# A change to a kernel

A Trainium2 kernel in Tile for eight cores. Each change is traced through the code before it is run; then its result is given, and at the end why.

## The inputs

From the reference program:

~~~python
D_MODEL = 2048
BATCH = 1
SEQ = 512
DEPTH = 1
CHUNK = 64
Q_BLOCK = 128
EPS = 1e-6
ROPE_THETA = 10000.0
M_HEADS = 4
M_DV = D_MODEL // 2 // M_HEADS
M_DQK = M_DV // 2
M_CONV = 4
GATE_CAP = 15.0
M_WIDTH = M_HEADS * M_DV
A_HEADS = 8
A_DH = D_MODEL // 2 // A_HEADS // 2
A_DV = 2 * A_DH
A_WIDTH = A_HEADS * A_DV
D_FF = -(-8 * D_MODEL // (3 * 256)) * 256
N_MQK = M_HEADS * M_DQK
IN_SIZES = (N_MQK, N_MQK, M_WIDTH, M_WIDTH, M_HEADS, M_HEADS,
            2 * A_HEADS * A_DH, 2 * A_HEADS * A_DH, A_WIDTH)
N_IN = sum(IN_SIZES)
kernel_name = "hybrid_mlstm_diffattn_block"
_drawn_inputs = setup_float32
def setup_float32(seed: int = 0) -> dict:
    key = jax.random.key(0)
    ks = jax.random.split(key, 20)
    f32 = jnp.float32
    def nrm(k, shape, s):
        return s * jax.random.normal(k, shape, f32)
    return {
        "x": nrm(ks[0], (BATCH, SEQ, D_MODEL), 1.0),
        "norm1_g": 1.0 + nrm(ks[1], (DEPTH, D_MODEL), 0.02),
        "w_in": nrm(ks[2], (DEPTH, D_MODEL, N_IN), D_MODEL ** -0.5),
        "conv_w": nrm(ks[3], (DEPTH, M_CONV, 2 * N_MQK), M_CONV ** -0.5),
        "conv_b": nrm(ks[4], (DEPTH, 2 * N_MQK), 0.02),
        "b_igate": nrm(ks[5], (DEPTH, M_HEADS), 0.1),
        "b_fgate": jnp.linspace(3.0, 6.0, M_HEADS, dtype=f32)[None, :] + nrm(ks[6], (DEPTH, M_HEADS), 0.1),
        "mnorm_g": 1.0 + nrm(ks[7], (DEPTH, M_HEADS, M_DV), 0.02),
        "lambda_q1": nrm(ks[8], (DEPTH, A_DH), 0.1),
        "lambda_k1": nrm(ks[9], (DEPTH, A_DH), 0.1),
        "lambda_q2": nrm(ks[10], (DEPTH, A_DH), 0.1),
        "lambda_k2": nrm(ks[11], (DEPTH, A_DH), 0.1),
        "subln_g": 1.0 + nrm(ks[12], (DEPTH, A_DV), 0.02),
        "w_out": nrm(ks[13], (DEPTH, M_WIDTH + A_WIDTH, D_MODEL), (M_WIDTH + A_WIDTH) ** -0.5),
        "norm2_g": 1.0 + nrm(ks[14], (DEPTH, D_MODEL), 0.02),
        "w_gate": nrm(ks[15], (DEPTH, D_MODEL, D_FF), D_MODEL ** -0.5),
        "w_up": nrm(ks[16], (DEPTH, D_MODEL, D_FF), D_MODEL ** -0.5),
        "w_down": nrm(ks[17], (DEPTH, D_FF, D_MODEL), D_FF ** -0.5),
        "final_g": 1.0 + nrm(ks[18], (D_MODEL,), 0.02),
    }
def setup_float32(seed=0):
    import zlib
    import numpy as np
    out = dict(_drawn_inputs(seed))
    spreads = {}
    factors = {'conv_b': 8.0,
     'b_igate': 64.0,
     'mnorm_g': 89.601,
     'lambda_k1': 8.0,
     'lambda_q2': 8.0,
     'subln_g': 65.441,
     'norm2_g': 12.471,
     'final_g': 22.878}
    for name, (base, spread) in spreads.items():
        noise = np.random.default_rng([zlib.crc32(name.encode()), seed]).standard_normal(out[name].shape)
        drawn = base * np.exp(spread * noise) if base else spread * noise
        out[name] = __import__('jax').numpy.asarray(drawn.astype(out[name].dtype))
    for name, factor in factors.items():
        out[name] = (out[name] * factor).astype(out[name].dtype)
    return out
def setup_inputs():
    return {k: jnp.asarray(v).astype(jnp.bfloat16) for k, v in setup_float32(0).items()}
~~~

## The kernel

This version passes the check below. Parts that the changes do not touch are left out, as marked.

~~~python
import math
import ml_dtypes
import numpy as np
import concourse.bass as bass
from concourse import mybir
ACT = mybir.ActivationFunctionType
ALU = mybir.AluOpType
BF = mybir.dt.bfloat16
F32 = mybir.dt.float32
AX = mybir.AxisListType
EPS = 1e-6
def input_shard_spec():
    eight = ("core_a", "core_b", "hbm")
    return {
        "x": (None, None, eight),
        "norm1_g": (None, eight),
        "norm2_g": (None, eight),
        "conv_w": (None, None, ("hbm", "core_a", "core_b")),
        "conv_b": (None, ("hbm", "core_a", "core_b")),
        "mnorm_g": (None, ("core_a", "core_b"), "hbm"),
        "final_g": (eight,),
        "w_out": (None, None, eight),
# ... lines 23 to 48 left out
def _const_f32():
    s = np.arange(128)[:, None]
    t = np.arange(128)[None, :]
    mask = np.where(s <= t, 0.0, -1e30).astype(np.float32)
    ident = np.eye(128, dtype=np.float32)
    return np.concatenate([ident, mask], axis=1)
def kernel(tc, ins, outs):
    nc = tc.nc
    G = [list(range(8))]
    PE, DVE, SC, POOL, SP = nc.tensor, nc.vector, nc.scalar, nc.gpsimd, nc.sync
# ... lines 59 to 64 left out
    cf_d = nc.inline_tensor(_const_f32(), name="cf32")
    with tc.sbuf_pool(name="keep", bufs=1) as keep:
        ident_t = keep.tile([128, 128], BF, name="ident")
        cbf = keep.tile([128, 1408], BF, name="cbf_s")
        cf = keep.tile([128, 256], F32, name="cf_s")
        ident = ident_t[:]
        perm = cbf[:, 0:128]
        maskl = cbf[:, 128:256]
        maskr = cbf[:, 256:384]
        cos = cbf[:, 384:896]
        sin = cbf[:, 896:1408]
        identf = cf[:, 0:128]
        maskc = cf[:, 128:256]
        bufA = keep.tile([128, 12288], BF, tag="A", name="bufA")
        bufB = keep.tile([128, 12288], BF, tag="B", name="bufB")
        xT = bufB[:, 0:8192].rearrange("p (k t) -> p k t", k=16)
        wo = keep.tile([128, 16, 256], BF, name="wo")
        wg = keep.tile([128, 16, 768], BF, name="wg")
        catm = [keep.tile([128, 8, 256], BF, name=f"catm{h}") for h in range(2)]
        cata = [keep.tile([128, 8, 256], BF, name=f"cata{h}") for h in range(2)]
        xg = keep.tile([128, 2, 8, 2, 256], BF, name="xg")
        ss1g = keep.tile([128, 8, 36], F32, name="ss1g")
        ss2g = keep.tile([128, 2, 8, 2], F32, name="ss2g")
        hssg = keep.tile([128, 2, 8, 2], F32, name="hssg")
        onesf = keep.tile([128, 128], F32, name="onesf")
        onesb = keep.tile([128, 1], BF, name="onesb")
        mhalf = keep.tile([128, 4], F32, name="mhalf")
        gfb = keep.tile([128, 256], BF, name="gfb")
        vec1 = keep.tile([2, 128], BF, name="vec1")
        vec2 = keep.tile([32, 128], BF, name="vec2")
        v1T = keep.tile([128, 2], F32, name="v1T")
        vT = keep.tile([128, 32], F32, name="vT")
        x1b = keep.tile([128, 2, 512], BF, name="x1b")
        rs2bc = keep.tile([128, 512], F32, name="rs2bc")
        rs2h = keep.tile([128, 256], F32, name="rs2h")
        def rstd_from(ss, n, out_t, width, eps=EPS):
            DVE.tensor_scalar(out_t, ss, 1.0 / n, eps, ALU.mult, ALU.add)
            POOL.tensor_tensor(out_t, out_t, mhalf[:, 0:width], ALU.pow)
        def split(nat, name):
            hl = keep.tile([128, 2, 4], BF, name=name)
            DVE.tensor_copy(out=hl[:, 0, :], in_=nat[:])
            DVE.tensor_tensor(hl[:, 1, :], nat[:], hl[:, 0, :], ALU.subtract)
            return hl
        def row_mm(p, hl, t):
            for i in range(2):
                PE.matmul(p[:, t * 128:(t + 1) * 128], lhsT=hl[:, i, t:t + 1].to_broadcast([128, 128]), rhs=ident, start=(i == 0), stop=(i == 1))
        def bcast_cols(hl, p, dst):
            for t in range(4):
                row_mm(p, hl, t)
            SC.copy(dst, p[:])
        wgr = ins["w_gate"][0].rearrange("(k p) n -> p k n", p=128)
        wur = ins["w_up"][0].rearrange("(k p) n -> p k n", p=128)
        def gate_load(dst, after=None):
            if after is None:
                POOL.memset(dst, 0.0)
            else:
                POOL.tensor_copy(out=dst, in_=after)
        def load_cols(w, wr, lo, n, src, after=None):
            gate_load(w[0:1, 0:1, lo:lo + 1], after)
            SP.dma_start(out=w[:, :, lo:lo + n], in_=wr[:, :, src])
        with (
            tc.sbuf_pool(name="early", bufs=1) as ea,
            tc.psum_pool(name="ps", bufs=1) as ps,
        ):
          qkx_t = bufA[:, 0:4096].rearrange("p (r t) -> p r t", r=8)
          with (
            tc.collective(
                replica_groups=G,
                shared_outs=[xT, ss1g[:], qkx_t, hssg[:], xg[:], ss2g[:]] + [c[:] for c in catm + cata],
                sems=16,
            ) as cc,
            tc.manual_schedule(),
        ):
            s_ss1, s_qk, s_t0, s_t1, *s_rest = cc.sems
            s_h, s_cm, s_ca, s_x, s_s2 = (s_rest[2 * i:2 * i + 2] for i in range(5))
            def acc(shape=(128, 512), dt=F32):
                return ps.tile(list(shape), dt, tag="acc", bufs=6, name="acc")
            def tp(shape, dt=BF):
                return ps.tile(list(shape), dt, tag="tp", bufs=2, name="tp")
            def scr():
                return ea.tile([128, 515], F32, tag="scr", bufs=6, name="scr")
            def b1():
                return ea.tile([128, 512], BF, tag="b1", bufs=8, name="b1")
            def bcast(dst, src, sem, pat="R p f -> S p R f"):
                inc = cc.remote_dma_broadcast_einops(dst, src, remote_sem=sem, repeat=pat)
                cc.wait_inc(sem, inc, acquire=[dst])
            wT = [b[:, 8192 + i * 2048:10240 + i * 2048].rearrange("p (k c) -> p k c", k=16) for b in (bufA, bufB) for i in range(2)]
            wN = ea.tile([128, 16, 256], BF, name="wN")
            wG = ea.tile([128, 2, 8], BF, name="wG")
            xo = bufA[:, 4096:5120].rearrange("p (t d) -> p t d", t=4)
            xoT = ea.tile([128, 2, 2, 256], F32, name="xoT")
            xog = ea.tile([128, 2, 2, 256], F32, name="xog")
# ... lines 157 to 170 left out
            lamr = ea.tile([1, 4, 64], BF, name="lamr")
# ... lines 172 to 174 left out
            gb = ea.tile([128, 2, 4], BF, name="gb")
# ... lines 176 to 184 left out
            onesq = ea.tile([128, 128], BF, name="onesq")
# ... lines 186 to 188 left out
            def warm_up(n):
                pw = tp([128, 512], F32)
                for i in range(n):
                    PE.matmul(pw[:], lhsT=warm[:, 0:128], rhs=warm[:], start=True, stop=True)
# ... lines 193 to 206 left out
            pay = ea.tile([128, 36], F32, name="pay")
# ... lines 208 to 233 left out
            red = ea.tile([128, 36], F32, name="red")
            DVE.tensor_reduce(red[:], ss1g[:].rearrange("p r f -> p f r"), AX.X, ALU.add)
            rs1 = ea.tile([128, 4], F32, name="rs1")
# ... lines 237 to 240 left out
            gA = ea.tile([128, 1], F32, name="gA")
            DVE.tensor_scalar(gA[:], vT[:, SG:SG + 1], 0.8, None, ALU.mult)
            gh = ea.tile([128, 1], F32, name="gh")
            DVE.tensor_scalar(gh[:], vT[:, MG:MG + 1], 0.5, None, ALU.mult)
            gbf = ea.tile([128, 2], F32, name="gbf")
            DVE.tensor_scalar(gbf[:], gb[:, :, bass.ds(head, 1)].rearrange("o j h -> o (j h)"), 1.0 / 15.0, None, ALU.mult)
            zcol = ea.tile([128, 1], BF, name="zcol")
            DVE.memset(zcol[:], 0.0)
            tri = ea.tile([128, 128], BF, name="tri")
            DVE.tensor_scalar(tri[:], maskc, 0.0, None, ALU.is_ge)
            vx = ea.tile([128, 4, 130], BF, name="vx")
# ... lines 252 to 255 left out
            lp = ea.tile([1, 2, 64], F32, name="lp")
            lr = lamr[:].rearrange("o (a b) d -> o a b d", b=2)
            DVE.tensor_tensor(lp[:], lr[:, :, 0, :], lr[:, :, 1, :], ALU.mult)
            ls = ea.tile([1, 2], F32, name="ls")
            DVE.tensor_reduce(ls[:], lp[:], AX.X, ALU.add)
            SC.activation(ls[:], ls[:], ACT.Exp)
            l1 = ea.tile([1, 1], F32, name="l1")
# ... lines 263 to 266 left out
            gsb = ea.tile([128, 2, 4], F32, name="gsb")
# ... lines 268 to 270 left out
            er = ea.tile([128, 4], F32, name="er")
            SC.activation(er[:], gsb[:, 1, :], ACT.Exp, scale=-15.0)
            SC.activation(er[:], er[:], ACT.Ln, bias=1.0)
            EO = list(range(0, 16, 2)) + list(range(1, 16, 2))
            def projT(p, i, lo=0, hi=16, tsl=slice(0, 512), between=(), nb=1, order=range(16)):
                between = list(between)
                for kk in range(lo, hi):
                    k = order[kk]
                    PE.matmul(p[:], lhsT=wT[i][:, k, :], rhs=xT[:, k, tsl], start=(kk == 0), stop=(kk == 15))
                    for f in between[:nb]:
                        f()
                    del between[:nb]
                assert not between
            rs1bc = ea.tile([128, 512], F32, name="rs1bc")
# ... lines 285 to 297 left out
            cosr = ea.tile([128, 512], BF, name="cosr")
            sinr = ea.tile([128, 512], BF, name="sinr")
            POOL.tensor_tensor(cosr[:], cos, rs1bc[:], ALU.mult)
            POOL.tensor_tensor(sinr[:], sin, rs1bc[:], ALU.mult)
            nF = ea.tile([128, 4], F32, name="nF")
            DVE.tensor_reduce(nF[:], pf[:].rearrange("p m c -> p c m"), AX.X, ALU.add)
            an0 = ea.tile([128, 4], F32, name="an0")
            DVE.scalar_tensor_tensor(an0[:], gsb[:, 0, :], 15.0, nF[:], ALU.mult, ALU.add)
            an = ea.tile([128, 4], F32, name="an")
# ... lines 307 to 329 left out
            SP.dma_start(out=wT[3], in_=w_in[:, :, bass.ds(pid * 128 + 2048, 128)])
            gate_load(wo[0:1, 0:1, 0:1])
            SP.dma_start(out=wo[:], in_=ins["w_out"][0].rearrange("(k p) n -> p k n", p=128))
            dM = scr()[:, 0:512].rearrange("p (t c) -> p t c", t=4)
            POOL.tensor_tensor(dM[:], identf.unsqueeze(1).to_broadcast([128, 4, 128]), Mr[:].rearrange("p (t c) -> p t c", t=4), ALU.mult)
            Dt = ea.tile([128, 4, 512], BF, name="Dt")
            def decay(b, lo, hi, src, **kw):
                SC.activation(Dt[:, b, lo:hi], src, ACT.Exp, bias=an[:, b:b + 1], **kw)
# ... lines 338 to 343 left out
            def perm_mm(raw):
                pr = acc()
                PE.matmul(pr[:], lhsT=perm, rhs=raw[:], start=True, stop=True)
                return pr
# ... lines 348 to 355 left out
            kr = ea.tile([128, 512], BF, name="kr")
            DVE.tensor_tensor(kr[:], t1[:], t2[:], ALU.add)
            av = ea.tile([128, 4, 128], BF, name="av")
            pn = {}
            def nat_mm(t, c):
                if c == 0:
                    pn[t] = acc((128, 256))
                for k in range(4 * c, 4 * c + 4):
                    PE.matmul(pn[t][:], lhsT=xT[:, k, t * 128:(t + 1) * 128], rhs=wN[:, k, :], start=(k == 0), stop=(k == 15))
            def nat_av(t):
                SC.activation(av[:, t, :], pn[t][:, 0:128], ACT.Copy, scale=rs1[:, t:t + 1])
            def nat_vx(t):
                DVE.tensor_scalar(vx[:, t, 0:128], pn[t][:, 128:256], rs1[:, t:t + 1], None, ALU.mult)
            rope = {}
            def rope_raw():
                rope["raw"] = rawq = b1()
                SC.activation(rawq[:], pq[:], ACT.Copy, scale=0.125)
            def rope_t1():
                rope["t1"] = t1 = b1()
                DVE.tensor_tensor(t1[:], rope["raw"][:], cosr[:], ALU.mult)
            def rope_mm():
                rope["p"] = perm_mm(rope["raw"])
            def rope_t2():
                rope["t2"] = t2 = b1()
                DVE.tensor_tensor(t2[:], rope["p"][:], sinr[:], ALU.mult)
            qr = ea.tile([128, 512], BF, name="qr")
            def rope_add():
                DVE.tensor_tensor(qr[:], rope["t1"][:], rope["t2"][:], ALU.add)
            nlam = ea.tile([128, 1], F32, name="nlam")
            def lam_mm():
                rope["l"] = pl = tp([128, 1], F32)
                PE.matmul(pl[:], lhsT=onesf[0:1, :], rhs=l1[:], start=True, stop=True)
            def lam_cp():
                DVE.tensor_copy(out=nlam[:], in_=rope["l"][:])
            emt = ea.tile([128, 4], F32, name="emt")
            Mc = ea.tile([128, 4], F32, name="Mc")
            def mc(h):
                hs = slice(2 * h, 2 * h + 2)
                DVE.tensor_reduce(Mc[:, hs], dM[:, hs, :], AX.X, ALU.add)
                DVE.tensor_tensor(emt[:, hs], nF[:, hs], Mc[:, hs], ALU.subtract)
            def emt_exp(h):
                hs = slice(2 * h, 2 * h + 2)
                SC.activation(emt[:, hs], emt[:, hs], ACT.Exp)
            haT = [ea.tile([128, 256], BF, name=f"haT{h}") for h in range(2)]
# ... lines 400 to 402 left out
            def a_score(i):
                o = at[i]
                n = o.n = 128 * (i + 1)
                o.s = [acc()[:, 0:n] for c in range(2)]
                o.mx = ea.tile([128, 2], F32, name=f"mx{i}")
                o.sm = ea.tile([128, 2], F32, name=f"sm{i}")
                o.rr = ea.tile([128, 2], F32, name=f"rr{i}")
                o.ep = ea.tile([128, 1], F32, name=f"ep{i}")
                o.so = ea.tile([128, 1], F32, name=f"so{i}")
                for c in range(2):
                    cs = slice(c * 64, (c + 1) * 64)
                    PE.matmul(o.s[c], lhsT=qr[cs, i * 128:(i + 1) * 128], rhs=kr[cs, 0:n], start=True, stop=False)
                    PE.matmul(o.s[c][:, n - 128:n], lhsT=maskl[cs, :], rhs=maskr[cs, :], start=False, stop=True)
            def a_max(i, c):
                o = at[i]
                DVE.tensor_reduce(o.mx[:, c:c + 1], o.s[c], AX.X, ALU.max, negate=True)
            def a_exp(i, c):
                o = at[i]
                if c == 1:
                    o.pp = ea.tile([128, 2, 512], BF, tag="pp", bufs=2, name="pp")
                SC.activation(o.pp[:, c, 0:o.n], o.s[c], ACT.Exp, bias=o.mx[:, c:c + 1], accum_out=o.sm[:, c:c + 1])
            def a_rec(i):
                o = at[i]
                DVE.reciprocal(o.rr[:, 0:1], o.sm[:, 1:2])
            def a_fac(i):
                o = at[i]
                DVE.tensor_scalar(o.rr[:, 0:1], o.rr[:, 0:1], o.sm[:, 0:1], nlam[:], ALU.mult, ALU.mult)
            def a_mix(i):
                o = at[i]
                o.aa = b1()
                DVE.scalar_tensor_tensor(o.aa[:, 0:o.n], o.pp[:, 1, 0:o.n], o.rr[:, 0:1], o.pp[:, 0, 0:o.n], ALU.mult, ALU.add)
            def a_eps(i):
                o = at[i]
                POOL.tensor_scalar(o.ep[:], o.sm[:, 0:1], o.sm[:, 0:1], EPS, ALU.mult, ALU.mult)
            def a_tr(i):
                o = at[i]
                o.pt = tp([128, 512])
                for b in range(i + 1):
                    PE.transpose(o.pt[:, b * 128:(b + 1) * 128], o.aa[:, b * 128:(b + 1) * 128], ident)
            def a_cp(i):
                o = at[i]
                o.aT = b1()
                SC.copy(o.aT[:, 0:o.n], o.pt[:, 0:o.n])
            def a_pv(i):
                o = at[i]
                o.po = tp([128, 128], F32)
                for b in range(i + 1):
                    PE.matmul(o.po[:], lhsT=o.aT[:, b * 128:(b + 1) * 128], rhs=av[:, b, :], start=(b == 0), stop=(b == i))
            def a_sq(i):
                o = at[i]
                j = ea.tile([128, 128], BF, tag="aj", bufs=2, name="aj")
                SC.activation(j[:], o.po[:], ACT.Square, accum_out=o.so[:])
            def a_rms(i):
                o = at[i]
                DVE.tensor_scalar(o.so[:], o.so[:], 1.0 / 128.0, o.ep[:], ALU.mult, ALU.add)
            def a_pow(i):
                o = at[i]
                POOL.tensor_tensor(o.so[:], o.so[:], mhalf[:, 0:1], ALU.pow)
            def a_on(i):
                o = at[i]
                o.on = ea.tile([128, 128], BF, tag="on", bufs=2, name="on")
                DVE.tensor_scalar(o.on[:], o.po[:], o.so[:], None, ALU.mult)
            def a_out(i):
                o = at[i]
                o.pq = tp([128, 128])
                PE.transpose(o.pq[:], o.on[:], ident)
            def a_ha(i):
                SC.activation(haT[i // 2][:, (i % 2) * 128:(i % 2 + 1) * 128], at[i].pq[:], ACT.Copy, scale=gA[:])
            def send_ca(h):
                bcast(cata[h][:], haT[h][:], s_ca[h])
            Pt = ea.tile([128, 4, 512], BF, name="Pt")
            mt = [Tile_() for h in range(2)]
            qk = ea.tile([128, 2, 512], BF, name="qk")
            def qk_copy():
                DVE.tensor_copy(out=qk[:], in_=qkx[:, bass.ds(head * 2, 2), :])
            pms = {}
            def m_score(h, b0):
                hi = h * 256 + 256
                p = pms[h, b0] = acc((128, 2, 256))
                for b in (b0, b0 + 1):
                    lo = max(h * 256, b * 128)
                    PE.matmul(p[:, b - b0, 0:hi - lo], lhsT=qk[:, 1, b * 128:(b + 1) * 128], rhs=qk[:, 0, lo:hi], start=True, stop=True)
            def m_p(h, b0):
                hi = h * 256 + 256
                p = pms[h, b0]
                for b in (b0, b0 + 1):
                    lo = max(h * 256, b * 128)
                    DVE.tensor_tensor(Pt[:, b, lo:hi], p[:, b - b0, 0:hi - lo], Dt[:, b, lo:hi], ALU.mult)
            def m_num(h):
                o = mt[h]
                o.num = num = acc((128, 2, 129))
                o.ssn = ea.tile([128, 2], F32, name=f"ssn{h}")
                o.dn = ea.tile([128, 2, 2], F32, name=f"dn{h}")
                o.hss = ea.tile([128, 2], F32, name=f"hss{h}")
                o.hr = ea.tile([128, 2], F32, name=f"hr{h}")
                for i in range(2):
                    t = 2 * h + i
                    for b in range(t + 1):
                        PE.matmul(num[:, i, :], lhsT=Pt[:, b, t * 128:(t + 1) * 128], rhs=vx[:, b, 0:129], start=(b == 0), stop=(b == t))
            def m_sq(h):
                o = mt[h]
                for i in range(2):
                    j = ea.tile([128, 128], BF, tag="hj", bufs=2, name="hj")
                    SC.activation(j[:], o.num[:, i, 0:128], ACT.Square, accum_out=o.ssn[:, i:i + 1])
            def m_den(h):
                o = mt[h]
                dn = o.dn
                den = o.num[:, :, 128:129].rearrange("p i o -> p (i o)")
                DVE.scalar_tensor_tensor(dn[:, 0, :], den, -1.0, emt[:, 2 * h:2 * h + 2], ALU.mult, ALU.max)
                DVE.tensor_tensor(dn[:, 0, :], dn[:, 0, :], den, ALU.max)
                DVE.reciprocal(dn[:, 1, :], dn[:, 0, :])
                DVE.tensor_tensor(dn[:, 0, :], dn[:, 1, :], dn[:, 1, :], ALU.mult)
            def m_hss(h):
                o = mt[h]
                DVE.tensor_tensor(o.hss[:], o.ssn[:], o.dn[:, 0, :], ALU.mult)
            def send_h(h):
                bcast(hssg[:, h], mt[h].hss[:], s_h[h])
            def og_mm(h, c):
                if c == 0:
                    mt[h].pmo = acc((128, 256))
                projT(mt[h].pmo, 3, 4 * c, 4 * c + 4, tsl=slice(h * 256, h * 256 + 256))
            def og_mul(h):
                mt[h].og = og = scr()[:, 0:256]
                DVE.tensor_tensor(og[:], mt[h].pmo[:], rs1bc[:, h * 256:h * 256 + 256], ALU.mult)
            def og_tanh(h):
                og = mt[h].og
                SC.activation(og[:], og[:], ACT.Tanh, scale=0.5)
            def og_fin(h):
                og = mt[h].og
                POOL.tensor_scalar(og[:], og[:], gh[:], gh[:], ALU.mult, ALU.add)
            def m_hr(h):
                hr = mt[h].hr
                DVE.tensor_tensor(hr[:], hssg[:, h, bass.ds(head * 2, 1), :], hssg[:, h, bass.ds(head * 2 + 1, 1), :], ALU.add)
                DVE.tensor_scalar(hr[:], hr[:], 1.0 / 256, EPS, ALU.mult, ALU.add)
            def m_pow(h):
                hr = mt[h].hr
                POOL.tensor_tensor(hr[:], hr[:], mhalf[:, 0:2], ALU.pow)
            def m_h2(h):
                o = mt[h]
                DVE.tensor_tensor(o.hr[:], o.hr[:], o.dn[:, 1, :], ALU.mult)
                o.h2 = ea.tile([128, 2, 128], BF, name=f"h2{h}")
                DVE.tensor_tensor(o.h2[:], o.num[:, :, 0:128], o.hr[:].unsqueeze(2).to_broadcast([128, 2, 128]), ALU.mult)
            def m_tr(h):
                o = mt[h]
                o.ph = tp([128, 256])
                for i in range(2):
                    PE.transpose(o.ph[:, i * 128:(i + 1) * 128], o.h2[:, i, :], ident)
            def m_hm(h):
                o = mt[h]
                o.hmT = ea.tile([128, 256], BF, name=f"hmT{h}")
                DVE.tensor_tensor(o.hmT[:], o.ph[:], o.og[:], ALU.mult)
            def send_cm(h):
                bcast(catm[h][:], mt[h].hmT[:], s_cm[h])
            ss2 = ea.tile([128, 2, 2], F32, name="ss2")
            wt = [Tile_() for h in range(2)]
            def w_mm(h, q, first):
                o = wt[h]
                if first and q == 0:
                    o.po = acc((128, 2, 256))
                src, c = (cata[h], 8) if first else (catm[h], 0)
                m = q // 2
                for k in range((q % 2) * 4, (q % 2) * 4 + 4):
                    PE.matmul(o.po[:, m, :], lhsT=wo[:, c + k, m * 128:(m + 1) * 128], rhs=src[:, k, :], start=(first and q == 0 and k == 0), stop=(not first and q == 3 and k == 7), skip_group_check=True)
            def w_ca(h, q):
                w_mm(h, q, True)
            def w_cm(h, q):
                w_mm(h, q, False)
            def w_x1g(h):
                o = wt[h]
                o.x1g = b1()[:].rearrange("p (m t) -> p m t", m=2)
                for m in range(2):
                    DVE.scalar_tensor_tensor(o.x1g[:, m, :], o.po[:, m, :], vT[:, G2 + m:G2 + m + 1], xog[:, h, m, :], ALU.mult, ALU.add)
            def send_x(h):
                bcast(xg[:, h], wt[h].x1g, s_x[h], "R p m t -> S p R m t")
            def w_x1(h):
                o = wt[h]
                o.x1 = scr()[:, 0:512].rearrange("p (m t) -> p m t", m=2)
                DVE.tensor_tensor(o.x1, o.po[:], xoT[:, h], ALU.add)
            def w_x1a(h):
                o = wt[h]
                x1 = o.x1
                o.sq = b1()[:].rearrange("p (m t) -> p m t", m=2)
                SC.activation(o.sq, x1, ACT.Square)
                SC.copy(x1b[:, :, h * 256:(h + 1) * 256], x1)
            def w_ss(h):
                wt[h].pss = pss = tp([128, 2], F32)
                for i in range(2):
                    for m in range(2):
                        PE.matmul(pss[:, i:i + 1], lhsT=wt[h].sq[:, m, i * 128:(i + 1) * 128], rhs=onesb[:], start=(m == 0), stop=(m == 1))
            def w_sse(h):
                DVE.tensor_copy(out=ss2[:, h, :], in_=wt[h].pss[:])
                bcast(ss2g[:, h], ss2[:, h, :], s_s2[h])
            pgu = []
            def gu(p, w, j, hs, lo=0, hi=16):
                n = 512 if hs == slice(0, 2) else 256
                o = p[:, 0:512] if n == 512 else p[:, hs.start * 256:hs.start * 256 + 256]
                for k in range(lo, hi):
                    rhs = xg[:, hs, k // 2, k % 2, :]
                    PE.matmul(o.rearrange("p (h t) -> p h t", h=n // 256), lhsT=w[:, k, j * 128:(j + 1) * 128], rhs=rhs, start=(k == 0), stop=(k == 15))
            def gu_half(h, q):
                g = q // 4
                if h == 0 and q % 4 == 0:
                    pgu.append(acc())
                gu(pgu[g], wuh["w"] if g % 2 else wg, g // 2, slice(h, h + 1), (q % 4) * 4, (q % 4) * 4 + 4)
            def gua(q):
                gu_half(0, q)
            def gub(q):
                gu_half(1, q)
            wuh = {}
            def ld_wg0():
                load_cols(wg, wgr, 0, 256, bass.ds(odd * 768, 256))
            def ld_wu0():
                wuh["w"] = keep.tile([128, 12288], BF, tag="A", name="wu")[:].rearrange("p (k c) -> p k c", k=16)
                load_cols(wuh["w"], wur, 0, 256, bass.ds(odd * 768, 256))
            def ld_wg1():
                load_cols(wg, wgr, 256, 256, bass.ds(odd * 768 + 256, 256))
            def ld_wu1():
                load_cols(wuh["w"], wur, 256, 256, bass.ds(odd * 768 + 256, 256))
            def ld_wg2():
                load_cols(wg, wgr, 512, 128, bass.ds(odd * 768 + 512, 128))
            def ld_wu2():
                load_cols(wuh["w"], wur, 512, 128, bass.ds(odd * 768 + 512, 128))
            lam_mm()
            lam_cp()
            mc(1)
            nat_mm(1,0)
            rope_raw()
            nat_mm(0,0)
            emt_exp(1)
            rope_t1()
            mc(0)
            rope_mm()
            nat_mm(0,1)
            rope_t2()
            emt_exp(0)
            nat_mm(3,0)
            rope_add()
            nat_mm(0,2)
            qk_copy()
            a_score(1)
            m_score(0,0)
            a_max(1,1)
            nat_mm(0,3)
            m_p(0,0)
            a_exp(1,1)
            nat_mm(1,1)
            a_max(1,0)
            nat_av(0)
            nat_mm(1,2)
            a_rec(1)
            nat_vx(0)
            a_exp(1,0)
            a_score(0)
            nat_mm(1,3)
            a_fac(1)
            a_eps(1)
            a_max(0,1)
            a_max(0,0)
            a_score(3)
            a_exp(0,1)
            a_mix(1)
            a_exp(0,0)
            a_rec(0)
            a_max(3,1)
            a_tr(1)
            nat_av(1)
            og_mm(0,0)
            a_eps(0)
            a_cp(1)
            ld_wg0()
            a_fac(0)
            a_exp(3,1)
            og_mm(0,1)
            nat_vx(1)
            a_mix(0)
            m_num(0)
            a_max(3,0)
            a_tr(0)
            a_pv(1)
            nat_mm(2,0)
            a_cp(0)
            m_den(0)
            m_sq(0)
            a_pv(0)
            og_mm(0,2)
            a_sq(1)
            m_hss(0)
            a_sq(0)
            a_rms(1)
            og_mm(0,3)
            a_exp(3,0)
            a_rms(0)
            a_pow(1)
            a_rec(3)
            nat_mm(3,1)
            a_pow(0)
            a_on(1)
            nat_mm(2,1)
            a_eps(3)
            a_on(0)
            a_out(1)
            og_mul(0)
            a_out(0)
            a_ha(1)
            a_score(2)
            a_fac(3)
            send_h(0)
            a_ha(0)
            m_score(1,0)
            og_tanh(0)
            m_hr(0)
            nat_mm(2,2)
            a_max(2,1)
            m_pow(0)
            send_ca(0)
            a_max(2,0)
            nat_mm(2,3)
            a_exp(2,1)
            og_fin(0)
            m_h2(0)
            nat_mm(3,2)
            nat_av(2)
            a_exp(2,0)
            nat_vx(2)
            m_tr(0)
            og_mm(1,0)
            m_hm(0)
            a_eps(2)
            w_ca(0,0)
            m_p(1,0)
            send_cm(0)
            w_ca(0,1)
            a_mix(3)
            ld_wu0()
            w_ca(0,2)
            a_rec(2)
            a_tr(3)
            a_fac(2)
            w_ca(0,3)
            a_mix(2)
            a_cp(3)
            w_cm(0,0)
            w_cm(0,1)
            w_cm(0,2)
            w_cm(0,3)
            m_score(1,2)
            w_x1g(0)
            a_tr(2)
            nat_mm(3,3)
            a_cp(2)
            m_p(1,2)
            nat_av(3)
            a_pv(2)
            send_x(0)
            nat_vx(3)
            a_pv(3)
            a_sq(2)
            w_x1(0)
            m_num(1)
            a_sq(3)
            a_rms(2)
            og_mm(1,1)
            a_rms(3)
            a_pow(2)
            m_den(1)
            m_sq(1)
            og_mm(1,2)
            w_x1a(0)
            a_pow(3)
            a_on(2)
            og_mm(1,3)
            m_hss(1)
            a_on(3)
            a_out(3)
            og_mul(1)
            send_h(1)
            a_out(2)
            gua(0)
            og_tanh(1)
            m_hr(1)
            a_ha(2)
            m_pow(1)
            gua(1)
            a_ha(3)
            gua(2)
            og_fin(1)
            m_h2(1)
            send_ca(1)
            gua(3)
            m_tr(1)
            gua(4)
            m_hm(1)
            gua(5)
            send_cm(1)
            w_ca(1,0)
            w_ca(1,1)
            w_ca(1,2)
            w_ca(1,3)
            ld_wg1()
            w_cm(1,0)
            w_cm(1,1)
            w_cm(1,2)
            w_cm(1,3)
            gua(6)
            w_x1g(1)
            gua(7)
            gua(8)
            w_x1(1)
            gua(9)
            w_x1a(1)
            send_x(1)
            gua(10)
            gua(11)
            gua(12)
            w_ss(1)
            ld_wu1()
            gua(13)
            w_sse(1)
            w_ss(0)
            gua(14)
            w_sse(0)
            gua(15)
            gub(0)
            gub(1)
            gub(2)
            ld_wg2()
            gub(3)
            gub(4)
            gub(5)
            gub(6)
            gub(7)
            gub(8)
            ld_wu2()
            gub(9)
            gub(10)
            gub(11)
            gub(12)
            gub(13)
            gub(14)
            gub(15)
            wu = wuh["w"]
            load_cols(wg, wgr, 640, 128, slice(640, 768))
            load_cols(wu, wur, 640, 128, slice(640, 768))
            rs2 = keep.tile([128, 4], F32, name="rs2")
            DVE.tensor_reduce(rs2[:].rearrange("p (h i) -> p h i", h=2), ss2g[:].rearrange("p h r i -> p h i r"), AX.X, ALU.add)
            rstd_from(rs2[:], 2048, rs2[:], 4)
            rs2hl = split(rs2, "rs2hl")
            pg2 = acc()
            gu(pg2, wg, 2, slice(0, 2), 0, 4)
# ... lines 852 to 855 left out
            for j in range(2):
                g = keep.tile([128, 512], F32, name=f"g{j}")
                DVE.tensor_tensor(g[:], pgu[2 * j][:], rs2bc[:], ALU.mult)
                u = keep.tile([128, 512], F32, name=f"u{j}")
                DVE.tensor_tensor(u[:], pgu[2 * j + 1][:], rs2bc[:], ALU.mult)
                g0.append((g, u))
            g2 = keep.tile([128, 512], F32, name="g2")
            DVE.tensor_tensor(g2[:], pg2[:], rs2bc[:], ALU.mult)
        with (
            tc.sbuf_pool(name="late", bufs=1, reuse_waits="tile") as la,
            tc.psum_pool(name="ps2", bufs=1, reuse_waits="tile") as ps2,
            tc.manual_schedule(),
        ):
            def acc(shape=(128, 512), dt=F32):
                return ps2.tile(list(shape), dt, tag="acc", bufs=8, name="acc")
            actg = [la.tile([128, 8, 512 if j < 5 else 256], BF, name=f"actg{j}") for j in range(6)]
            fing = [la.tile([128, 2, 8, 64], F32, name=f"fing{t}") for t in range(4)]
            fssg = [la.tile([128, 8, 2], F32, name=f"fssg{t}") for t in range(4)]
            gfs = la.tile([128, 256], F32, name="gfs")
            DVE.tensor_scalar(gfs[:], gfb[:], 2048.0 ** 0.5, None, ALU.mult)
            wd = keep.tile([128, 12288], BF, tag="B", name="wd")[:, 0:11264].rearrange("p (k c) -> p k c", k=44)
            wdr = ins["w_down"][0].rearrange("(k p) n -> p k n", p=128)
            with tc.collective(replica_groups=G, shared_outs=[a[:] for a in actg + fing + fssg], sems=15) as cc:
                sems = cc.sems
                def bcast(dst, src, sem, pat="R p f -> S p R f"):
                    inc = cc.remote_dma_broadcast_einops(dst, src, remote_sem=sem, repeat=pat)
                    cc.wait_inc(sem, inc, acquire=[dst])
                def finish_act(j, pg, pu, n, rbc):
# ... lines 884 to 894 left out
                    a = la.tile([128, n], BF, tag="a", bufs=2, name="a")
                    DVE.tensor_tensor(a[:], s[:], u[:], ALU.mult)
                    bcast(actg[j][:], a[:], sems[j])
                def load_wd(c):
                    k = c * 11
                    gate_load(wd[0:1, k:k + 1, 0:1])
                    SP.dma_start(out=wd[:, k:k + 11, :], in_=wdr[:, k:k + 11, :])
# ... lines 902 to 920 left out
                def down(t, js, shared, hs=None):
                    tsl = slice(t * 128, (t + 1) * 128)
                    cs = slice(0, 256) if hs is None else slice(hs * 128, hs * 128 + 128)
                    n = cs.stop - cs.start
                    if (t, hs) not in pd:
                        p = pd[t, hs] = acc((128, n))
                        for m in range(2) if hs is None else (hs,):
                            lo = m * 128 - cs.start
                            PE.matmul(p[:, lo:lo + 128], lhsT=x1b[:, m, tsl], rhs=ident, start=(lo == 0), stop=False, skip_group_check=True)
                    p = pd[t, hs]
                    for j in js:
                        for r in range(8):
                            PE.matmul(p[:], lhsT=actg[j][:, r, tsl], rhs=wd[:, (r // 2) * 11 + (r % 2) * 6 + j, cs], start=False, stop=False, skip_group_check=True)
                    if shared:
                        for q in range(4):
                            PE.matmul(p[:], lhsT=actg[5][:, 2 * q + t // 2, (t % 2) * 128:(t % 2 + 1) * 128], rhs=wd[:, q * 11 + 5, cs], start=False, stop=(q == 3), skip_group_check=True)
                fins = {}
                def fin_half(t, c, src):
                    if t not in fins:
                        fins[t] = (la.tile([128, 2, 64], F32, tag="fin", bufs=2, name="fin"), la.tile([128, 2], F32, tag="fss", bufs=2, name="fss"))
                    fin, fss = fins[t]
                    j = la.tile([128, 128], BF, tag="fj", bufs=2, name="fj")
                    SC.activation(j[:], src, ACT.Square, accum_out=fss[:, c:c + 1])
                    DVE.tensor_tensor(fin[:, c, :].bitcast(BF), src, gfs[:, c * 128:c * 128 + 128], ALU.mult)
                def send_ss(t):
                    bcast(fssg[t][:], fins[t][1][:], sems[10 + t])
                def fin_send(t):
                    for c in range(2):
                        fin_half(t, c, pd[t, None][:, c * 128:c * 128 + 128])
                    send_ss(t)
                    bcast(fing[t][:], fins[t][0][:], sems[6 + t], "R p c f -> S p c R f")
                def fin_store(t):
                    r = la.tile([128, 1], F32, tag="r", bufs=2, name="r")
                    j = la.tile([128, 16], F32, tag="j8", bufs=2, name="j8")
                    DVE.scalar_tensor_tensor(j[:], fssg[t][:].rearrange("p r c -> p (r c)"), 2048 * EPS / 16, onesf[:, 0:16], ALU.add, ALU.mult, accum_out=r[:])
                    POOL.tensor_tensor(r[:], r[:], mhalf[:, 0:1], ALU.pow)
                    ot = la.tile([128, 8, 256], BF, tag="ot", bufs=2, name="ot")
                    def scale(c, rs):
                        DVE.tensor_scalar(ot[:, rs, c * 128:c * 128 + 128], fing[t][:, c, rs, :].bitcast(BF), r[:], None, ALU.mult)
                    scale(0, slice(0, 8))
                    for h in range(2):
                        rs = slice(h * 4, h * 4 + 4)
                        scale(1, rs)
                        q = SC if (t == 3 and h == 1) else SP
                        q.dma_start(out=out[t * 128:(t + 1) * 128, h * 1024:(h + 1) * 1024].rearrange("p (r c) -> p r c", r=4), in_=ot[:, rs, :])
                down(0, range(4), False)
                down(1, range(4), False)
                down(0, (4,), True)
                fin_send(0)
                down(1, (4,), True)
                fin_send(1)
                down(2, range(5), True)
                fin_send(2)
                fin_store(0)
                down(3, range(5), True, 0)
                fin_store(1)
                fin_store(2)
                fin_half(3, 0, pd[3, 0][:])
                bcast(fing[3][:, 0], fins[3][0][:, 0, :], sems[9])
                down(3, range(5), True, 1)
                fin_half(3, 1, pd[3, 1][:])
                send_ss(3)
                bcast(fing[3][:, 1], fins[3][0][:, 1, :], sems[14])
                fin_store(3)
~~~

## The check

Each version is built for the chip and then run in the instruction-level simulator with its race detector on. The run must end, and the outputs must be finite and agree with the reference within bounds. A version can fail by a data race, a semaphore race, a deadlock, NaN or inf, wrong values, a read of memory that it has not written, or a refusal by the build. The simulator fills memory that was never written with NaN and refuses most reads of bytes that still belong to an earlier tile. Tile gives a tile its slot at its first write; tiles of one tag take their slots in the order in which the code first writes them, while other ready work may be reordered; a deadlock over slots is found when the kernel is built.

## Change 1, to the kernel above

~~~diff
--- before.py
+++ after.py
@@ -624,215 +624,215 @@
                 load_cols(wuh["w"], wur, 512, 128, bass.ds(odd * 768 + 512, 128))
             lam_mm()
             lam_cp()
+            mc(0)
+            nat_mm(0,0)
+            rope_raw()
+            nat_mm(0,1)
+            emt_exp(0)
+            rope_t1()
             mc(1)
+            rope_mm()
+            nat_mm(0,2)
+            rope_t2()
+            emt_exp(1)
+            nat_mm(0,3)
+            rope_add()
             nat_mm(1,0)
-            rope_raw()
-            nat_mm(0,0)
-            emt_exp(1)
-            rope_t1()
-            mc(0)
-            rope_mm()
-            nat_mm(0,1)
-            rope_t2()
-            emt_exp(0)
-            nat_mm(3,0)
-            rope_add()
-            nat_mm(0,2)
+            nat_av(0)
             qk_copy()
+            a_score(0)
+            nat_vx(0)
             a_score(1)
-            m_score(0,0)
+            a_max(0,1)
+            nat_mm(2,0)
+            a_max(1,0)
+            a_exp(0,1)
+            nat_mm(1,1)
+            a_max(0,0)
             a_max(1,1)
-            nat_mm(0,3)
-            m_p(0,0)
+            a_exp(0,0)
+            nat_mm(1,2)
+            a_rec(0)
             a_exp(1,1)
-            nat_mm(1,1)
-            a_max(1,0)
-            nat_av(0)
-            nat_mm(1,2)
+            a_fac(0)
+            a_eps(0)
+            nat_mm(1,3)
+            a_mix(0)
+            a_exp(1,0)
             a_rec(1)
-            nat_vx(0)
-            a_exp(1,0)
-            a_score(0)
-            nat_mm(1,3)
+            a_score(2)
+            nat_av(1)
             a_fac(1)
             a_eps(1)
-            a_max(0,1)
-            a_max(0,0)
+            a_tr(0)
+            nat_mm(2,1)
+            nat_vx(1)
+            a_cp(0)
+            a_max(2,0)
+            a_pv(0)
             a_score(3)
-            a_exp(0,1)
+            a_sq(0)
             a_mix(1)
-            a_exp(0,0)
-            a_rec(0)
+            ld_wg0()
+            og_mm(0,0)
+            a_max(2,1)
+            a_tr(1)
             a_max(3,1)
-            a_tr(1)
-            nat_av(1)
-            og_mm(0,0)
-            a_eps(0)
+            og_mm(0,1)
+            a_exp(2,1)
+            og_mm(0,2)
+            a_exp(3,1)
+            a_rec(2)
+            a_rms(0)
+            a_max(3,0)
+            og_mm(0,3)
+            a_pow(0)
+            a_exp(2,0)
+            nat_mm(2,2)
+            a_rec(3)
+            og_mul(0)
             a_cp(1)
-            ld_wg0()
-            a_fac(0)
-            a_exp(3,1)
-            og_mm(0,1)
-            nat_vx(1)
-            a_mix(0)
+            a_eps(2)
+            m_score(0,0)
+            a_fac(2)
+            og_tanh(0)
+            a_on(0)
+            a_pv(1)
+            ld_wu0()
+            nat_mm(2,3)
+            m_p(0,0)
+            og_fin(0)
+            a_sq(1)
+            a_exp(3,0)
+            m_score(1,0)
+            a_rms(1)
+            a_mix(2)
+            a_pow(1)
             m_num(0)
-            a_max(3,0)
-            a_tr(0)
-            a_pv(1)
-            nat_mm(2,0)
-            a_cp(0)
+            nat_av(2)
+            m_score(1,2)
+            m_p(1,0)
+            m_sq(0)
+            a_eps(3)
+            a_tr(2)
+            nat_mm(3,0)
+            a_cp(2)
             m_den(0)
-            m_sq(0)
-            a_pv(0)
-            og_mm(0,2)
-            a_sq(1)
+            nat_mm(3,1)
+            a_on(1)
+            nat_mm(3,2)
             m_hss(0)
-            a_sq(0)
-            a_rms(1)
-            og_mm(0,3)
-            a_exp(3,0)
-            a_rms(0)
-            a_pow(1)
-            a_rec(3)
-            nat_mm(3,1)
-            a_pow(0)
-            a_on(1)
-            nat_mm(2,1)
-            a_eps(3)
-            a_on(0)
+            m_p(1,2)
             a_out(1)
-            og_mul(0)
+            nat_mm(3,3)
+            a_ha(1)
+            a_fac(3)
+            nat_vx(2)
             a_out(0)
-            a_ha(1)
-            a_score(2)
-            a_fac(3)
+            a_pv(2)
+            a_mix(3)
+            a_ha(0)
+            og_mm(1,0)
             send_h(0)
-            a_ha(0)
-            m_score(1,0)
-            og_tanh(0)
+            a_sq(2)
+            nat_av(3)
             m_hr(0)
-            nat_mm(2,2)
-            a_max(2,1)
+            a_tr(3)
+            a_rms(2)
+            send_ca(0)
+            nat_vx(3)
             m_pow(0)
-            send_ca(0)
-            a_max(2,0)
-            nat_mm(2,3)
-            a_exp(2,1)
-            og_fin(0)
+            og_mm(1,1)
+            a_cp(3)
+            m_num(1)
+            a_pow(2)
             m_h2(0)
-            nat_mm(3,2)
-            nat_av(2)
-            a_exp(2,0)
-            nat_vx(2)
+            a_pv(3)
+            m_sq(1)
+            a_on(2)
+            og_mm(1,2)
+            m_den(1)
+            a_sq(3)
             m_tr(0)
-            og_mm(1,0)
+            og_mm(1,3)
+            a_rms(3)
+            m_hss(1)
             m_hm(0)
-            a_eps(2)
+            a_pow(3)
             w_ca(0,0)
-            m_p(1,0)
+            og_mul(1)
+            send_h(1)
+            w_ca(0,1)
+            a_on(3)
+            og_tanh(1)
             send_cm(0)
-            w_ca(0,1)
-            a_mix(3)
-            ld_wu0()
+            m_hr(1)
+            a_out(3)
+            a_out(2)
+            og_fin(1)
             w_ca(0,2)
-            a_rec(2)
-            a_tr(3)
-            a_fac(2)
+            a_ha(3)
+            a_ha(2)
             w_ca(0,3)
-            a_mix(2)
-            a_cp(3)
+            m_pow(1)
+            send_ca(1)
+            m_h2(1)
             w_cm(0,0)
             w_cm(0,1)
+            m_tr(1)
             w_cm(0,2)
+            m_hm(1)
             w_cm(0,3)
-            m_score(1,2)
-            w_x1g(0)
-            a_tr(2)
-            nat_mm(3,3)
-            a_cp(2)
-            m_p(1,2)
-            nat_av(3)
-            a_pv(2)
-            send_x(0)
-            nat_vx(3)
-            a_pv(3)
-            a_sq(2)
-            w_x1(0)
-            m_num(1)
-            a_sq(3)
-            a_rms(2)
-            og_mm(1,1)
-            a_rms(3)
-            a_pow(2)
-            m_den(1)
-            m_sq(1)
-            og_mm(1,2)
-            w_x1a(0)
-            a_pow(3)
-            a_on(2)
-            og_mm(1,3)
-            m_hss(1)
-            a_on(3)
-            a_out(3)
-            og_mul(1)
-            send_h(1)
-            a_out(2)
-            gua(0)
-            og_tanh(1)
-            m_hr(1)
-            a_ha(2)
-            m_pow(1)
-            gua(1)
-            a_ha(3)
-            gua(2)
-            og_fin(1)
-            m_h2(1)
-            send_ca(1)
-            gua(3)
-            m_tr(1)
-            gua(4)
-            m_hm(1)
-            gua(5)
             send_cm(1)
             w_ca(1,0)
+            w_x1g(0)
             w_ca(1,1)
             w_ca(1,2)
+            w_x1(0)
+            send_x(0)
             w_ca(1,3)
-            ld_wg1()
+            w_x1a(0)
             w_cm(1,0)
             w_cm(1,1)
             w_cm(1,2)
+            ld_wg1()
             w_cm(1,3)
+            w_ss(0)
+            w_x1g(1)
+            gua(0)
+            w_sse(0)
+            w_x1(1)
+            gua(1)
+            gua(2)
+            w_x1a(1)
+            gua(3)
+            gua(4)
+            gua(5)
+            send_x(1)
             gua(6)
-            w_x1g(1)
+            w_ss(1)
             gua(7)
+            w_sse(1)
             gua(8)
-            w_x1(1)
+            ld_wu1()
             gua(9)
-            w_x1a(1)
-            send_x(1)
             gua(10)
             gua(11)
             gua(12)
-            w_ss(1)
-            ld_wu1()
             gua(13)
-            w_sse(1)
-            w_ss(0)
             gua(14)
-            w_sse(0)
+            ld_wg2()
             gua(15)
             gub(0)
             gub(1)
             gub(2)
-            ld_wg2()
             gub(3)
+            ld_wu2()
             gub(4)
             gub(5)
             gub(6)
             gub(7)
             gub(8)
-            ld_wu2()
             gub(9)
             gub(10)
             gub(11)
@@ -937,7 +937,7 @@
                 fins = {}
                 def fin_half(t, c, src):
                     if t not in fins:
-                        fins[t] = (la.tile([128, 2, 64], F32, tag="fin", bufs=2, name="fin"), la.tile([128, 2], F32, tag="fss", bufs=2, name="fss"))
+                        fins[t] = (la.tile([128, 2, 64], F32, tag="fin", bufs=4, name="fin"), la.tile([128, 2], F32, tag="fss", bufs=4, name="fss"))
                     fin, fss = fins[t]
                     j = la.tile([128, 128], BF, tag="fj", bufs=2, name="fj")
                     SC.activation(j[:], src, ACT.Square, accum_out=fss[:, c:c + 1])
@@ -954,7 +954,7 @@
                     j = la.tile([128, 16], F32, tag="j8", bufs=2, name="j8")
                     DVE.scalar_tensor_tensor(j[:], fssg[t][:].rearrange("p r c -> p (r c)"), 2048 * EPS / 16, onesf[:, 0:16], ALU.add, ALU.mult, accum_out=r[:])
                     POOL.tensor_tensor(r[:], r[:], mhalf[:, 0:1], ALU.pow)
-                    ot = la.tile([128, 8, 256], BF, tag="ot", bufs=2, name="ot")
+                    ot = la.tile([128, 8, 256], BF, tag="ot", bufs=4, name="ot")
                     def scale(c, rs):
                         DVE.tensor_scalar(ot[:, rs, c * 128:c * 128 + 128], fing[t][:, c, rs, :].bitcast(BF), r[:], None, ALU.mult)
                     scale(0, slice(0, 8))
@@ -969,14 +969,14 @@
                 fin_send(0)
                 down(1, (4,), True)
                 fin_send(1)
+                fin_store(0)
+                fin_store(1)
                 down(2, range(5), True)
                 fin_send(2)
-                fin_store(0)
                 down(3, range(5), True, 0)
-                fin_store(1)
-                fin_store(2)
                 fin_half(3, 0, pd[3, 0][:])
                 bcast(fing[3][:, 0], fins[3][0][:, 0, :], sems[9])
+                fin_store(2)
                 down(3, range(5), True, 1)
                 fin_half(3, 1, pd[3, 1][:])
                 send_ss(3)
~~~

### Trace

1. Hunks in order.
 - Hunk 1 reorders the early call list. It touches tags `acc` (6 banks), `tp` (2 banks), `scr` (6), `b1` (8), `pp`, `on`, `aj`, `hj` and tag A, plus the broadcasts on `s_h`, `s_ca`, `s_cm`, `s_x`, `s_s2`.
 - Hunk 2 raises `fin` and `fss` from 2 to 4 buffers.
 - Hunk 3 raises `ot` from 2 to 4.
 - Hunk 4 moves `fin_store(0)`, `fin_store(1)` before `down(2, ...)` and `fin_store(2)` behind the first half of tile 3.

2. `acc`: does a first write ever meet six tiles whose readers come later on the list?
 - `pq` goes at `rope_raw`, the rope product at `rope_t2`.
 - At `a_score(0)`: pn0, pn1 and two scores make 4.
 - `nat_vx(0)` frees pn0, so `a_score(1)` makes 5 and `nat_mm(2,0)` makes 6.
 - Before `a_score(2)` all four exps of blocks 0 and 1 are listed: pn1, pn2 and two make 4.
 - `nat_vx(1)` precedes `a_score(3)`: 5. `og_mm(0,0)` makes 6.

3. The next `acc` write is `m_score(0,0)`. `a_exp(2,1)`, `a_exp(3,1)`, `a_exp(2,0)` and `og_mul(0)` precede it, leaving pn2, one score and the new tile: 3. Later peaks stay below six: num0, the last score tile, pn2, pn3. At the end, the two `wt` tiles are read by `w_x1g` and `w_x1` before `pgu` grows to four and `pg2` follows.

4. Would strict rotation of slots matter? pn2 would then block `m_score(0,0)` until `nat_mm(2,3)`, which is later on the tensor queue. The first version has the same shape: pn3 opens at its early `nat_mm(3,0)` and ends at `nat_mm(3,3)`, long after `a_score(3)`, so rotation would have hung it too. Slots are taken from whichever are free, so the counts of step 2 govern.

5. `tp`, two slots:
 - pt0 is freed by `a_cp(0)`. po0 with pt1: 2.
 - `a_cp(1)` and `a_on(0)` precede `a_pv(1)`. po1 with pt2: 2.
 - `a_cp(2)` and `a_on(1)` precede `a_out(1)`; `a_ha(1)` precedes `a_out(0)`. pq0 with po2: 2.
 - `a_ha(0)` precedes `a_tr(3)`: po2 with pt3. `a_cp(3)` precedes `a_pv(3)`: po2 with po3.
 - `a_on(2)` precedes `m_tr(0)`: po3 with ph. `m_hm(0)` and `a_on(3)` precede `a_out(3)`, `a_out(2)`.
 - Both `a_ha` precede `m_tr(1)`.
 No third tile is ever demanded.

6. Does any read precede its writer?
 - `o.pp` is created in the c==1 call, and `a_exp(i,1)` comes first for all i. `a_rec` follows it; `a_fac` and `a_eps` follow `a_exp(i,0)`, for i=3 as well.
 - `m_num(0)` follows `m_p(0,0)`, `nat_vx(0)` and `nat_vx(1)`. `m_num(1)` follows `m_p(1,0)`, `m_p(1,2)`, `nat_vx(2)`, `nat_vx(3)`.
 - `a_pv(2)` and `a_pv(3)` follow `nat_av(2)` and `nat_av(3)`.
 - `m_hss` follows `m_sq` and `m_den`; `m_hm` follows `og_fin`.
 - `w_ca` and `w_cm` follow their sends; `gua` follows `send_x(0)`, `gub` follows `send_x(1)`.
 Every listed producer precedes its consumer, so neither the engine queues nor the cross-core waits form a cycle.

7. `ld_wu0` moves up and takes tag A. `qk_copy` is already listed; `og_mm` uses `wT[3]`, which lies in `bufB`. No moved call reads `bufA` afterwards. `gua` and `gub` read columns 0:256 only, written by `ld_wg0` and `ld_wu0`; the later loads fill other columns.

8. Accumulation: in `w_mm` only q=0, k=0 starts, and the second column half finds cleared bits, as the Trainium skill's PSUM page allows. Each `wt[h]` still gets ca then cm, and interleaved groups lie in other banks.

9. Late part: `fin_store(0)` and `fin_store(1)` follow `fin_send(0)` and `fin_send(1)`, so every core has sent before it waits. Four `fin` buffers remove reuse altogether. `ot` is read by the stores on SP and SC, with no reuse either.

10. Space: growth is 8192 (`ot`) + 1024 (`fin`) + about 64 bytes. Printed `keep` tiles come to about 137376 bytes, printed late tiles to about 74750 before the change, so about 221400 after. The Trainium skill's SBUF page gives 229376 active, about 212992 after descriptor scratch. The passing version already stands at about 212128 without any tiles in the left-out lines of `finish_act`; even one 1024-byte tile there passes 212992, so the scratch seems not to be charged. About 8 KB would remain for the unseen tiles; the total cannot be formed, and this stays open.

11. Forecast: no ordering, slot or initialisation fault follows from the list. The riskiest new access is `m_score(0,0)` with pn2 open, closed by `a_exp(2,0)` and `og_mul(0)` before it. The remaining doubt is a build refusal for space from the larger `ot`. A pass is the likelier result.

Verdict before the run: it passes the check (chance of passing: 68 in 100).

### Result

The version was refused by the build.

~~~text
ValueError: Not enough space for pool "late" with 82.0625 kb per partition, max_allocated=0 in MemoryType.SB. There was 73.59375 kb per partition left
Pool allocated at kernel.py:1015
~~~

## Trying a fix

Pool "late" asks for 82.0625 KB per partition and the message leaves it 73.59375, a shortfall of 8.46875. With slots rounded up to 32 bytes, the printed `la` tiles come to 73 KB before the change, 0.59375 inside the limit. Change 1 adds two `ot` slots (8 KB), two `fin` slots (1 KB) and two `fss` slots (0.0625), giving exactly 82.0625. Step 10 had that growth but left the limit open. `ot` at 2 alone leaves 74.0625, still 0.46875 over, and `ot` at 3 cannot fit at all. The repair also takes one 512-byte `fin` slot; `fss`, its partner per token tile, goes to 3 with it. The request becomes 73.53125. The three-deep send buffers and both reorderings stay.

~~~diff
--- before.py
+++ after.py
@@ -938,5 +938,5 @@
                 def fin_half(t, c, src):
                     if t not in fins:
-                        fins[t] = (la.tile([128, 2, 64], F32, tag="fin", bufs=4, name="fin"), la.tile([128, 2], F32, tag="fss", bufs=4, name="fss"))
+                        fins[t] = (la.tile([128, 2, 64], F32, tag="fin", bufs=3, name="fin"), la.tile([128, 2], F32, tag="fss", bufs=3, name="fss"))
                     fin, fss = fins[t]
                     j = la.tile([128, 128], BF, tag="fj", bufs=2, name="fj")
@@ -955,5 +955,5 @@
                     DVE.scalar_tensor_tensor(j[:], fssg[t][:].rearrange("p r c -> p (r c)"), 2048 * EPS / 16, onesf[:, 0:16], ALU.add, ALU.mult, accum_out=r[:])
                     POOL.tensor_tensor(r[:], r[:], mhalf[:, 0:1], ALU.pow)
-                    ot = la.tile([128, 8, 256], BF, tag="ot", bufs=4, name="ot")
+                    ot = la.tile([128, 8, 256], BF, tag="ot", bufs=2, name="ot")
                     def scale(c, rs):
                         DVE.tensor_scalar(ot[:, rs, c * 128:c * 128 + 128], fing[t][:, c, rs, :].bitcast(BF), r[:], None, ALU.mult)
~~~

The pool should fit with 0.0625 KB to spare. `ot` for tiles 2 and 3 now waits for the stores of tiles 0 and 1, and the last `fin` waits for the first send; all those are listed earlier, so no cycle follows. The remaining risk is a fault in the reordered early list that the refusal hid, though a recount of `acc`, `tp`, `pp` and `on` stays within their slots. Chance of passing: 84 in 100.

The patched version passed the check.

The run confirms that the late pool fits with two `ot` slots and three each of `fin` and `fss`, and that hunks 1 and 4 hold under the check; the patched version was not run on a chip. The patch cures the fault. It gives up all of hunk 3 and half of the slots that hunk 2 added, so later tiles reuse slots again. The margin left is 0.0625 KB, so any new late tile above 64 bytes needs a fresh count.

## Why change 1 failed

The deciding rule is the pool's space limit: each tag takes `bufs` slots of its largest tile, and the late pool gets only what the `keep` tiles leave. The Trainium skill's page on SBUF gives the size behind it, about 208 KiB usable of 224 active. Before the change `bufs=2` for `ot`, `fin` and `fss` kept these lines inside it, with 608 bytes to spare. The reordered calls add no tile and play no part in the refusal.

On a chip. The build refuses this version, so no program exists and nothing reaches a chip.

The trace in hindsight. Step 10 went wrong. Its sums were sound: 137376 bytes of printed `keep` tiles and about 221400 in all, against about 208 KiB. It then set the limit aside with "so the scratch seems not to be charged", reasoning that "even one 1024-byte tile there passes 212992". That tile was assumed, never shown. The printed tiles of the passing version, 212128 bytes, lie just below the stated size, which supports that size and gives no ground for 229376.

The printed sum alone, 221408 bytes, exceeded the limit by about 8,600. The build found it 8672 bytes over, and the small difference is not explained by the printed tiles. Because the late request equals the printed late tiles exactly, that difference likely belongs to left-out `keep` lines.

Step 11 did name a refusal for space as the remaining doubt, but ranked it below a pass. The patched version ran the reordered lists of hunks 1 and 4 and passed, which agrees with steps 2 to 8.

To carry over. When a change raises `bufs`, or adds or enlarges a tile, in a pool opened beside a long-lived one, add the printed tiles of both, every slot counted, against the usable size the skill page states. Where lines are left out, that sum is only a lower bound. Do not enlarge that size to make room for tiles that are only supposed to exist.
